# A change to a kernel

A Trainium2 kernel in Tile. Each change is traced through the code before it is run; then its result is given, and at the end why.

## The inputs

From the reference program:

~~~python
D_MODEL = 1024
BATCH = 1
SEQ = 128
DEPTH = 2
DEC_BATCH = 1
DEC_SEQ = 1024
PAST_LEN = 128
GRID_W = 64
N_MIXERS = 2
N_FNET = (DEPTH + 1) // 2
N_HGRN = DEPTH // 2
FNET_GROUPS = 4
FNET_GROUP_DIM = D_MODEL // FNET_GROUPS
HGRN_EXPAND = 128
HGRN_HEADS = D_MODEL // HGRN_EXPAND
HGRN_DK = HGRN_EXPAND
HGRN_DV = D_MODEL // HGRN_HEADS
CHUNK = 32
D_FF = 4 * D_MODEL
N_MOD = 6
EPS = 1e-6
POS_BASE = 10000.0
kernel_name = "hybrid_fnet_hgrn2_diffusion_step"
_drawn_inputs = setup_inputs
def setup_inputs(seed: int = 0) -> dict:
    key = jax.random.key(seed)
    ks = jax.random.split(key, 20)
    f32 = jnp.float32
    nrm = lambda k, s, sc: jax.random.normal(k, s, f32) * sc
    return {
        "x_prompt": nrm(ks[0], (BATCH, SEQ, D_MODEL), 1.0),
        "x_sample": nrm(ks[1], (DEC_BATCH, DEC_SEQ, D_MODEL), 1.0),
        "state_hgrn": nrm(ks[2], (DEC_BATCH, N_HGRN, 2, HGRN_HEADS, HGRN_DK, HGRN_DV), 0.5),
        "c": nrm(ks[3], (DEC_BATCH, D_MODEL), 1.0),
        "c_ctx": nrm(ks[4], (D_MODEL,), 1.0),
        "ada_w": nrm(ks[5], (DEPTH, D_MODEL, N_MOD * D_MODEL), 0.5 * D_MODEL ** -0.5),
        "ada_b": nrm(ks[6], (DEPTH, N_MOD * D_MODEL), 0.02),
        "norm_mix": 1.0 + nrm(ks[7], (DEPTH, D_MODEL), 0.05),
        "norm_mlp": 1.0 + nrm(ks[8], (DEPTH, D_MODEL), 0.05),
        "fnet_wo": nrm(ks[9], (N_FNET, D_MODEL, D_MODEL), D_MODEL ** -0.5),
        "hgrn_w_in": nrm(ks[10], (N_HGRN, D_MODEL, 5 * D_MODEL), D_MODEL ** -0.5),
        "hgrn_lb": nrm(ks[11], (2, DEPTH, D_MODEL), 1.0),
        "hgrn_norm": 1.0 + nrm(ks[12], (N_HGRN, HGRN_DV), 0.05),
        "hgrn_wo": nrm(ks[13], (N_HGRN, D_MODEL, D_MODEL), D_MODEL ** -0.5),
        "mlp_w1": nrm(ks[14], (DEPTH, D_MODEL, D_FF), D_MODEL ** -0.5),
        "mlp_w2": nrm(ks[15], (DEPTH, D_FF, D_MODEL), D_FF ** -0.5),
        "norm_final": 1.0 + nrm(ks[16], (D_MODEL,), 0.05),
    }
def setup_inputs(seed=0):
    import zlib
    import numpy as np
    out = dict(_drawn_inputs(seed))
    spreads = {}
    factors = {'state_hgrn': 8.0, 'hgrn_norm': 7.179}
    for name, (base, spread) in spreads.items():
        noise = np.random.default_rng([zlib.crc32(name.encode()), seed]).standard_normal(out[name].shape)
        drawn = base * np.exp(spread * noise) if base else spread * noise
        out[name] = __import__('jax').numpy.asarray(drawn.astype(out[name].dtype))
    for name, factor in factors.items():
        out[name] = (out[name] * factor).astype(out[name].dtype)
    return out
~~~

## The kernel

This version passes the check below. Parts that the changes do not touch are left out, as marked.

~~~python
import itertools
import math
from contextlib import ExitStack
import numpy as np
import concourse.bass as bass
import concourse.tile as tile
from concourse import mybir
F32 = mybir.dt.float32
F32R = mybir.dt.float32r
U8 = mybir.dt.uint8
BF16 = mybir.dt.bfloat16
AF = mybir.ActivationFunctionType
ALU = mybir.AluOpType
PSUM = bass.MemoryType.PSUM
DRAM = bass.MemoryType.DRAM
P = 128
D = 1024
KT = D // P
LS = 1024
LP = 128
T = LS + LP
CH = 384
NC = T // CH
GRID_W = 64
ROWS = LS // GRID_W
NF = 4 * D // P
FB = 4
NBLK = NF // FB
HEADS = 8
EPS = 1e-6
NX = 322
NY = 256
PASSES = ((0, 0), (0, 1), (1, 0))
def spans(c):
    a, b = c * CH, (c + 1) * CH
    out = []
    if a < LS:
        out.append((a, min(b, LS), 0))
    if b > LS:
        out.append((max(a, LS), b, 1))
    return out
def run_all(gen):
    for _ in gen:
        pass
class Net:
    def __init__(self, ctx, tc, io):
        self.tc, self.nc, self.io, self.ctx = tc, tc.nc, io, ctx
        self.n = 0
    def pool(self, name, bufs=1, **kw):
        kw.setdefault("reuse_waits", "tile")
        return self.tc.alloc_tile_pool(name=name, bufs=bufs, **kw)
    def t(self, pool, shape, dt, tag, bufs=None):
        self.n += 1
        return pool.tile(shape, dt, tag=tag, name=f"{tag}_{self.n}", bufs=bufs)
    def tmp(self, *shape):
        n = math.prod(shape)
        t = self.t(self.tp, [P, CH], F32, "tmp", 5)[:, 0:n]
        return t.rearrange("p (a b) -> p a b", b=shape[1]) if len(shape) > 1 else t
    def split(self, pool, src, shape, tag, bufs=None):
        nc = self.nc
        hi = self.t(pool, shape, F32R, tag + "h", bufs)
        lo = self.t(pool, shape, F32R, tag + "l", bufs)
        nc.scalar.copy(out=hi, in_=src)
        nc.vector.tensor_sub(out=lo, in0=src, in1=hi.bitcast(F32))
        return hi, lo
    def mm3(self, out, pairs, first=True, last=True):
        n = len(pairs) * 3
        i = 0
        for w, h in pairs:
            for a, b in PASSES:
                self.nc.tensor.matmul(out=out, lhsT=w[a], rhs=h[b], start=first and i == 0, stop=last and i == n - 1)
                i += 1
    def setup(self):
        nc, io = self.nc, self.io
        cp = self.cp = self.pool("const")
        self.ident = cp.tile([P, P], F32, name="ident")
        self.ones = cp.tile([P, P], F32, name="ones")
        self.nhalf = cp.tile([P, 16], F32, name="nhalf")
        self.vec = cp.tile([P, 5, KT], F32, name="vec")
        self.adab = cp.tile([P, 2, 6, KT], F32, name="adab")
        self.s = cp.tile([P, KT, 2], F32, name="s_silu")
        cc = cp.tile([P, KT, 2], F32, name="cc")
        sg = cp.tile([P, KT, 2], F32, name="cc_sig")
        nc.sync.dma_start(out=cc, in_=io["cc"])
        nc.sync.dma_start(out=self.ident, in_=io["ident"])
        nc.sync.dma_start(out=self.vec, in_=io["vec"])
        nc.sync.dma_start(out=self.adab, in_=io["adab"])
        nc.vector.memset(self.ones, 1.0)
        nc.vector.memset(self.nhalf, -0.5)
        nc.scalar.activation(out=sg, in_=cc, func=AF.Sigmoid)
        nc.vector.tensor_mul(out=self.s, in0=cc, in1=sg)
        self.mod = {}
        self.A = {}
    def cond_rows(self):
        nc = self.nc
        self.sb = self.cond.tile([P, 2, D], F32, name="s_rows")
        sg = self.t(self.rp, [P, D], F32, "ft2", 2)
        for b in range(2):
            nc.sync.dma_start(out=self.sb[:, b, :], in_=self.io["crow"][b:b + 1, :].partition_broadcast(P))
            nc.scalar.activation(out=sg, in_=self.sb[:, b, :], func=AF.Sigmoid)
            nc.vector.tensor_mul(out=self.sb[:, b, :], in0=self.sb[:, b, :], in1=sg)
    def mod_tile(self, layer, part):
        t = self.cp.tile([P, KT, 2], F32, name=f"mod{layer}_{part}")
        self.mod[layer, part] = t
        return t
    def add_bias(self, layer, part, ps):
        self.nc.vector.tensor_add(out=self.mod_tile(layer, part), in0=ps,
                                  in1=self.adab[:, layer, part, :].unsqueeze(2).broadcast_to([P, KT, 2]))
    def make_A(self, layer, part, g):
        A = self.cp.tile([P, KT, 2], F32, name=f"A{layer}_{part}")
        self.nc.vector.scalar_tensor_tensor(out=A, in0=self.mod[layer, part], scalar=1.0,
                                            in1=self.vec[:, g, :].unsqueeze(2).broadcast_to([P, KT, 2]),
                                            op0=ALU.add, op1=ALU.mult)
        self.A[layer, part] = A
    def bank(self):
        self.nb = getattr(self, "nb", 0) + 1
        return self.t(self.ps, [P, 512], F32, "zo"[self.nb % 2], 3)
    def ada_pe(self, layer, part, rawp):
        nc = self.nc
        rows = [self.bank() for _ in range(2)]
        for k in range(KT):
            w = self.t(rawp, [P, D], F32, "adaw", 3)
            nc.sync.dma_start(out=w, in_=self.io["ada0"][k * P:(k + 1) * P, part * D:(part + 1) * D])
            for i in range(2):
                nc.tensor.matmul(out=rows[i][0:2, :], lhsT=self.s[:, k, :], rhs=w[:, i * 512:(i + 1) * 512],
                                 start=k == 0, stop=k == KT - 1)
        ps = self.bank()[:, 0:2 * KT].rearrange("p (j b) -> p j b", b=2)
        for i in range(2):
            r = self.t(rawp, [2, 512], F32, "traw", 3)
            nc.scalar.copy(out=r, in_=rows[i][0:2, :])
            for j in range(4):
                nc.tensor.matmul(out=ps[:, 4 * i + j, :], lhsT=r[:, j * P:(j + 1) * P], rhs=self.ident[0:2, 0:2],
                                 start=True, stop=True)
        self.add_bias(layer, part, ps)
    def ada_dve(self, layer, part, rawp, junkp, bufs):
        nc = self.nc
        m = self.t(self.cp, [P, KT, 2], F32, "adaraw", 3)
        for j in range(KT):
            w = self.t(rawp, [P, D], F32, "adaw", bufs)
            nc.sync.dma_start(out=w, in_=self.io["ada1"][layer, part * KT + j])
            for b in range(2):
                jk = self.t(junkp, [P, D], BF16, "junk", 1)
                nc.vector.scalar_tensor_tensor(out=jk, in0=w, scalar=1.0, in1=self.sb[:, b, :], op0=ALU.mult,
                                               op1=ALU.mult, accum_out=m[:, j, b:b + 1])
            if j < KT - 1:
                yield
        self.add_bias(layer, part, m)
        yield
    def fnet(self):
        nc, io = self.nc, self.io
        xp = self.xp = self.pool("x")
        self.tp = self.pool("tmp")
        rp = self.rp = self.pool("fraw")
        ep = self.pool("eo")
        self.cond = self.pool("cond", side="right")
        uvp = self.pool("uv", side="right")
        self.ps = self.pool("ps", space=PSUM)
        er = self.t(rp, [ROWS, D // 2], F32, "traw", 3)
        sel = self.t(self.tp, [ROWS, LS], F32, "nacc", 1)
        ec = rp.tile([P, D // 2], F32, name="ec")
        nc.sync.dma_start(out=er, in_=io["er"])
        nc.sync.dma_start(out=sel, in_=io["sel"])
        nc.sync.dma_start(out=ec, in_=io["ec"])
        ms = self.cp.tile([P, 10], F32, name="ms")
        rs = self.cp.tile([P, 10], F32, name="rs")
        nrs = self.cp.tile([P, 10], F32, name="nrs")
        tabs = {"te": [], "to": []}
        def load_tab(nm, i):
            r = self.t(rp, [P, 512], F32, "traw", 3)
            nc.sync.dma_start(out=r, in_=io[nm][i])
            tabs[nm].append(self.split(uvp, r, [P, 512], "tab", 4))
        def stats(i, x):
            jk = self.t(rp, [P, D], BF16, "junk", 1)
            nc.scalar.activation(out=jk, in_=x, func=AF.Square, accum_out=ms[:, i:i + 1])
        def rstd(sl):
            nc.vector.tensor_scalar(out=rs[:, sl], in0=ms[:, sl], scalar1=1.0 / D, scalar2=EPS,
                                    op0=ALU.mult, op1=ALU.add)
            nc.gpsimd.tensor_tensor(out=rs[:, sl], in0=rs[:, sl], in1=self.nhalf[:, 0:sl.stop - sl.start], op=ALU.pow)
            nc.vector.tensor_scalar(out=nrs[:, sl], in0=rs[:, sl], scalar1=-1.0, scalar2=None, op0=ALU.mult)
        uv = {"u": [], "v": []}
        halves = []
        def half(nm, sc, i):
            f = self.t(rp, [P, D], F32, "ft2", 2)
            nc.vector.scalar_tensor_tensor(out=f, in0=halves[i][1], scalar=sc[:, 2 * i + 1:2 * i + 2],
                                           in1=halves[i][0], op0=ALU.mult, op1=ALU.add)
            uv[nm].append(self.split(uvp, f, [P, D], nm, 4))
        for i in range(4):
            xs = []
            for o, j in ((0, i), (1, i + 4)):
                x = self.t(xp, [P, D], F32, f"x{2 * i + o}")
                nc.sync.dma_start(out=x, in_=io["xtok"][j * P:(j + 1) * P, :])
                pe = self.t(self.ps, [P, 512], F32, "m", 2)
                nc.tensor.matmul(out=pe, lhsT=sel[:, j * P:(j + 1) * P], rhs=er, start=True, stop=True)
                nc.vector.tensor_add(out=x[:, 0:512], in0=x[:, 0:512], in1=pe)
                nc.vector.tensor_add(out=x[:, 512:D], in0=x[:, 512:D], in1=ec)
                stats(2 * i + o, x)
                xs.append(x)
            load_tab("te", i)
            rstd(slice(2 * i, 2 * i + 2))
            un = xs[0]
            nc.scalar.activation(out=un, in_=xs[0], func=AF.Copy, scale=rs[:, 2 * i:2 * i + 1])
            halves.append((un, xs[1]))
            half("u", rs, i)
        self.ada_pe(0, 1, rp)
        self.make_A(0, 1, 0)
        for i in range(4):
            half("v", nrs, i)
        A = self.A[0, 1]
        pn = self.t(self.tp, [P, D], F32, "nacc", 1)
        nc.sync.dma_start(out=pn, in_=io["xtok"][LS:T, :])
        stats(8, pn)
        rstd(slice(8, 9))
        nc.vector.tensor_scalar(out=pn, in0=pn, scalar1=rs[:, 8:9], scalar2=None, op0=ALU.mult)
        tp = rp.tile([P, P], F32, name="tp")
        nc.sync.dma_start(out=tp, in_=io["tp"])
        csr = self.t(rp, [P, 2, 2, P], F32, "traw", 3)
        nc.sync.dma_start(out=csr, in_=io["cs"])
        cs2 = []
        for e in range(2):
            hi, lo = (self.t(self.tp, [P, 2, P], F32R, "tmp", 5) for _ in "hl")
            nc.scalar.copy(out=hi, in_=csr[:, e])
            nc.vector.tensor_sub(out=lo, in0=csr[:, e], in1=hi.bitcast(F32))
            cs2.append((hi, lo))
        altr = self.t(rp, [P, KT, 4], F32, "traw", 3)
        nc.sync.dma_start(out=altr, in_=io["alt"])
        alt = rp.tile([P, KT, 4], F32R, name="alt")
        nc.scalar.copy(out=alt, in_=altr)
        for i in range(4):
            load_tab("to", i)
        wraw = []
        for g in range(4):
            ab = []
            for q, nm in enumerate(("wf", "wr")):
                t = self.t(xp, [P, D], F32, f"x{2 * g + q}")
                nc.sync.dma_start(out=t, in_=io[nm][g])
                ab.append(t)
            wraw.append(ab)
        def scaled_split(dst, sl, src, sc):
            nc.scalar.activation(out=dst[0][:, sl], in_=src, func=AF.Copy, scale=sc)
            nc.vector.scalar_tensor_tensor(out=dst[1][:, sl], in0=src, scalar=sc, in1=dst[0][:, sl].bitcast(F32),
                                           op0=ALU.mult, op1=ALU.subtract)
        def put(dst, sl, src):
            nc.scalar.copy(out=dst[0][:, sl], in_=src)
            nc.vector.tensor_sub(out=dst[1][:, sl], in0=src, in1=dst[0][:, sl].bitcast(F32))
        def zero(t, sl):
            nc.vector.memset(t[0][:, sl].bitcast(F32), 0.0)
            nc.vector.memset(t[1][:, sl].bitcast(F32), 0.0)
        def zt(tag):
            return [self.t(ep, [P, NX], F32R, tag + s, 2) for s in "hl"]
        E = {}
        We, Wo = [], []
        EARLY = 5
        def transform(xy, src, tab, N):
            alt_ps = self.t(self.ps, [P, 512], F32, "m", 2)
            pss = {}
            def acc(j, i):
                if i == 0:
                    pss[j] = self.bank()
                self.mm3(pss[j], [([w[:, j * P:(j + 1) * P] for w in uv[src][i]], tabs[tab][i])], i == 0, i == 3)
            if xy == "X":
                for i in range(4):
                    for j in range(EARLY):
                        acc(j, i)
            pq = {}
            for j in range(KT):
                if j not in pss:
                    for i in range(4):
                        acc(j, i)
                ps = pss[j]
                Ps, Qs = zt("P"), zt("Q")
                pq[j] = (Ps, Qs)
                a0, a1 = A[:, j, 0:1], A[:, j, 1:2]
                if xy == "X":
                    pp = self.t(self.ps, [P, 512], F32, "m", 2)[:, 0:P]
                    nc.tensor.matmul(out=pp, lhsT=pn[:, j * P:(j + 1) * P], rhs=tp, start=True, stop=True)
                    scaled_split(Ps, slice(0, 257), ps[:, 0:257], a0)
                    scaled_split(Ps, slice(257, 322), pp[:, 0:65], a1)
                    scaled_split(Qs, slice(1, 256), ps[:, 257:512], a0)
                    scaled_split(Qs, slice(258, 321), pp[:, 65:128], a1)
                    zero(Qs, slice(0, 1))
                    zero(Qs, slice(256, 258))
                    zero(Qs, slice(321, 322))
                else:
                    scaled_split(Ps, slice(0, 256), ps[:, 0:256], a0)
                    scaled_split(Qs, slice(0, 256), ps[:, 256:512], a0)
                for b in range(2):
                    nc.tensor.matmul(out=alt_ps[0:4, 0:N], lhsT=alt[:, j, :], rhs=Ps[b][:, 0:N],
                                     start=j == 0 and b == 0, stop=j == KT - 1 and b == 1)
                next(ada)
                if xy == "Y":
                    if j == 1:
                        shift()
                    if j == 3:
                        self.ada_pe(0, 2, rp)
                if j % 2 == 1:
                    g = j // 2
                    for e in range(2):
                        pe = self.bank()
                        self.mm3(pe[:, 0:N], [([cs[:, q, :] for cs in cs2[e]],
                                               [h[:, 0:N] for h in pq[2 * g + q][e]]) for q in range(2)])
                        NE = N + 2 if xy == "X" and e == 0 else N
                        E[xy, e, g] = [self.t(ep, [P, NE], F32R, f"E{xy}{e}{s}", 4) for s in "hl"]
                        put(E[xy, e, g], slice(0, N), pe[:, 0:N])
            E[xy, "alt"] = [self.t(ep, [4, N + 2 if xy == "X" else N], F32R, f"Ea{xy}{s}") for s in "hl"]
            put(E[xy, "alt"], slice(0, N), alt_ps[0:4, 0:N])
        ada = itertools.chain(*(self.ada_dve(0, part, rp, rp, 3) for part in (0, 3, 4)))
        def shift():
            shL = self.cp.tile([P, KT, 2], F32, name="shL")
            for b, L in ((0, LS), (1, LP)):
                nc.vector.tensor_scalar(out=shL[:, :, b], in0=self.mod[0, 0][:, :, b], scalar1=math.sqrt(L),
                                        scalar2=None, op0=ALU.mult)
            shs = self.split(self.cp, shL, [P, KT, 2], "shs")
            for g in range(4):
                pe = self.bank()
                self.mm3(pe[:, 0:2], [([cs[:, q, :] for cs in cs2[0]], [h[:, 2 * g + q, :] for h in shs])
                                      for q in range(2)])
                put(E["X", 0, g], slice(NX, NX + 2), pe[:, 0:2])
            pe = self.bank()
            for j in range(KT):
                for b in range(2):
                    nc.tensor.matmul(out=pe[0:4, 0:2], lhsT=alt[:, j, :], rhs=shs[b][:, j, :],
                                     start=j == 0 and b == 0, stop=j == KT - 1 and b == 1)
            put(E["X", "alt"], slice(NX, NX + 2), pe[0:4, 0:2])
        self.cond_rows()
        transform("X", "u", "te", NX)
        for a, b in wraw:
            e = self.t(rp, [P, D], F32, "ft2", 2)
            nc.vector.tensor_add(out=e, in0=b, in1=a)
            We.append(self.split(uvp, e, [P, D], "u", 4))
            nc.vector.tensor_sub(out=b, in0=b, in1=a)
        transform("Y", "v", "to", NY)
        for g, (a, b) in enumerate(wraw):
            Wo.append(self.split(uvp, b, [P, D], "v", 4))
        w1 = self.t(rp, [4, D], F32, "ft2", 2)
        nc.sync.dma_start(out=w1, in_=io["w128"])
        W128 = [self.split(uvp, w1[:, q * 512:(q + 1) * 512], [4, 512], "tab", 4) for q in range(2)]
        erT = self.t(rp, [P, 4, ROWS], F32, "traw", 3)
        ecT = self.t(rp, [P, 4, GRID_W], F32, "traw", 3)
        nc.sync.dma_start(out=erT, in_=io["erT"])
        nc.sync.dma_start(out=ecT, in_=io["ecT"])
        self.x = []
        for d in range(KT):
            x = self.t(xp, [P, T], F32, f"x{d}")
            self.x.append(x)
            nc.sync.dma_start(out=x, in_=io["xT"][d])
            v = x[:, 0:LS].rearrange("p (r c) -> p r c", c=GRID_W)
            if d < 4:
                e = erT[:, d, :].unsqueeze(2).broadcast_to([P, ROWS, GRID_W])
            else:
                e = ecT[:, d - 4, :].unsqueeze(1).broadcast_to([P, ROWS, GRID_W])
            nc.vector.tensor_add(out=v, in0=v, in1=e)
        gt = self.mod[0, 2]
        self.new_acc()
        for d in range(KT):
            x = self.x[d]
            dsl = slice(d * P, (d + 1) * P)
            w128 = [w[:, d % 4 * P:(d % 4 + 1) * P] for w in W128[d // 4]]
            def cols(start, step, n):
                return bass.AP(x.tensor, x.offset + start, ap=[list(x.ap[0]), [step, n]])
            pa, bg = {}, {}
            g0, g1 = gt[:, d, 0:1], gt[:, d, 1:2]
            for xy, N in (("X", NX), ("Y", NY)):
                pa[xy], pb = self.bank(), self.bank()
                bg[xy] = self.tmp(N)
                NE = N + 2 if xy == "X" else N
                self.mm3(pa[xy][:, 0:NE], [([w[:, dsl] for w in We[g]], E[xy, 0, g]) for g in range(4)]
                         + [(w128, E[xy, "alt"])])
                self.mm3(pb[:, 0:N], [([w[:, dsl] for w in Wo[g]], E[xy, 1, g]) for g in range(4)])
                n0 = min(N, 257)
                nc.scalar.activation(out=bg[xy][:, 0:n0], in_=pb[:, 0:n0], func=AF.Copy, scale=g0)
                if N > n0:
                    nc.scalar.activation(out=bg[xy][:, n0:N], in_=pb[:, n0:N], func=AF.Copy, scale=g1)
            for q, (sc, col) in enumerate(((g0, 0), (g1, LS))):
                xv = x[:, col:col + 1]
                nc.vector.scalar_tensor_tensor(out=xv, in0=pa["X"][:, NX + q:NX + q + 1], scalar=sc, in1=xv,
                                               op0=ALU.mult, op1=ALU.add)
            for xy, a, b, start, step, sc, op in (
                ("X", 0, 257, 0, 2, g0, ALU.add), ("X", 1, 256, LS - 2, -2, g0, ALU.subtract),
                ("X", 257, 322, LS, 1, g1, ALU.add), ("X", 258, 321, T - 1, -1, g1, ALU.subtract),
                ("Y", 0, 256, 1, 2, g0, ALU.add), ("Y", 0, 256, LS - 1, -2, g0, ALU.subtract),
            ):
                xv = cols(start, step, b - a)
                nc.vector.scalar_tensor_tensor(out=xv, in0=pa[xy][:, a:b], scalar=sc, in1=xv, op0=ALU.mult, op1=ALU.add)
                nc.vector.tensor_tensor(out=xv, in0=xv, in1=bg[xy][:, a:b], op=op)
            self.square(d, range(NC))
            next(ada)
        self.make_A(0, 4, 2)
        mk = self.t(rp, [P, 7, P], F32, "adaw", 3)
        nc.sync.dma_start(out=mk, in_=io["mask"])
        self.mask = self.cp.tile([P, 7, P], U8, name="mask")
        nc.vector.tensor_copy(out=self.mask, in_=mk)
        self.gn = self.cp.tile([P, 1], F32, name="gn")
        nc.sync.dma_start(out=self.gn, in_=io["gn"])
        self.lower_bounds()
        uvp.release()
        ep.release()
        rp.release()
    def new_acc(self):
        self.nacc = self.t(self.tp, [P, T], F32, "nacc", 1)
    def square(self, d, chunks):
        nc = self.nc
        for c in chunks:
            cs = slice(c * CH, (c + 1) * CH)
            if d == 0:
                nc.scalar.activation(out=self.nacc[:, cs], in_=self.x[d][:, cs], func=AF.Square)
            else:
                sq = self.tmp(CH)
                nc.scalar.activation(out=sq, in_=self.x[d][:, cs], func=AF.Square)
                nc.vector.tensor_add(out=self.nacc[:, cs], in0=self.nacc[:, cs], in1=sq)
    def rms(self, c):
        nc = self.nc
        n = CH // P
        ps = self.t(self.ps, [P, 512], F32, "m", 2)
        for i in range(n):
            a = c * CH + i * P
            nc.tensor.matmul(out=ps[:, i:i + 1], lhsT=self.nacc[:, a:a + P], rhs=self.ones[:, 0:1],
                             start=True, stop=True)
        m = self.t(self.tp, [P, n], F32, "nms", 2)
        r = self.t(self.tp, [P, n], F32, "nrs", 2)
        nc.vector.tensor_scalar(out=m, in0=ps[:, 0:n], scalar1=1.0 / D, scalar2=EPS, op0=ALU.mult, op1=ALU.add)
        nc.gpsimd.tensor_tensor(out=r, in0=m, in1=self.nhalf[:, 0:n], op=ALU.pow)
        dg = self.tmp(n, P)
        nc.vector.tensor_tensor(out=dg, in0=self.ident.unsqueeze(1).broadcast_to([P, n, P]),
                                in1=r.unsqueeze(2).broadcast_to([P, n, P]), op=ALU.mult)
        rb = self.t(self.ps, [P, 512], F32, "m", 2)
        nc.tensor.matmul(out=rb[:, 0:CH], lhsT=self.ones, rhs=dg.rearrange("p a b -> p (a b)"), start=True, stop=True)
        return rb[:, 0:CH]
    def norm_h(self, c, A, sh):
        nc = self.nc
        rb = self.rms(c)
        hi = self.t(self.hp, [P, KT, CH], F32R, f"hh{c}", 1)
        lo = self.t(self.hp, [P, KT, CH], F32R, f"hl{c}", 1)
        for d in range(KT):
            t = self.tmp(CH)
            for a, b, q in spans(c):
                l = slice(a - c * CH, b - c * CH)
                nc.vector.scalar_tensor_tensor(out=t[:, l], in0=self.x[d][:, a:b], scalar=A[:, d, q:q + 1],
                                               in1=rb[:, l], op0=ALU.mult, op1=ALU.mult)
                nc.scalar.activation(out=hi[:, d, l], in_=t[:, l], func=AF.Identity, bias=sh[:, d, q:q + 1])
                nc.vector.scalar_tensor_tensor(out=lo[:, d, l], in0=t[:, l], scalar=sh[:, d, q:q + 1],
                                               in1=hi[:, d, l].bitcast(F32), op0=ALU.add, op1=ALU.subtract)
        self.h[c] = (hi, lo)
    def unit(self, src, pool=None, bufs=2):
        raw = self.t(self.wp, [P, KT, P], F32, "raw", 2)
        self.nc.sync.dma_start(out=raw, in_=src)
        return self.split(pool or self.wp, raw, [P, KT, P], "w", bufs)
    def residual(self, ps, c, d, gt):
        for a, b, q in spans(c):
            xs = self.x[d][:, a:b]
            self.nc.vector.scalar_tensor_tensor(out=xs, in0=ps[:, a - c * CH:b - c * CH], scalar=gt[:, d, q:q + 1],
                                                in1=xs, op0=ALU.mult, op1=ALU.add)
    def mlp(self, layer, before_block, after_chunk):
        nc, io = self.nc, self.io
        wp = self.pool(f"mlp{layer}")
        gt = self.mod.get((layer, 5))
        for blk in range(NBLK):
            a = {}
            for f in range(FB):
                w = self.unit(io["w1"][layer, blk * FB + f])
                for c in range(NC):
                    z = self.t(self.ps, [P, 512], F32, "z", 3)[:, 0:CH]
                    self.mm3(z, [([q[:, k, :] for q in w], [q[:, k, :] for q in self.h[c]]) for k in range(KT)])
                    r = self.tmp(CH)
                    nc.scalar.activation(out=r, in_=z, func=AF.Relu)
                    s = self.tmp(CH)
                    nc.scalar.activation(out=s, in_=r, func=AF.Square)
                    a[f, c] = self.split(wp, s, [P, CH], "a", FB * NC)
            before_block(blk)
            gt = self.mod[layer, 5]
            def w2(d, pool=wp, bufs=2):
                raw = self.t(wp, [P, FB, P], F32, "raw2", 2)
                nc.sync.dma_start(out=raw, in_=io["w2"][layer, blk, d])
                w = self.t(pool, [P, 2, FB, P], F32R, "w2", bufs)
                nc.scalar.copy(out=w[:, 0], in_=raw)
                nc.vector.tensor_sub(out=w[:, 1], in0=raw, in1=w[:, 0].bitcast(F32))
                return w[:, 0], w[:, 1]
            def out(w, d, c):
                o = self.t(self.ps, [P, 512], F32, "o", 3)[:, 0:CH]
                self.mm3(o, [([q[:, f, :] for q in w], a[f, c]) for f in range(FB)])
                self.residual(o, c, d, gt)
# ... lines 481 to 485 left out
            else:
                self.new_acc()
                lp = self.pool(f"last{layer}", side="right")
                ws = [w2(d) if d < 2 else w2(d, lp, 6) for d in range(KT)]
                for c in range(NC):
# ... lines 491 to 496 left out
    def hgrn(self, xd, after_chunk):
        nc, io = self.nc, self.io
        sp = self.pool("hs")
        pp = self.ps
        NK = T // P
        lb, olb = self.lb, self.olb
        mask, gn = self.mask, self.gn
        hs = self.h
        def project(h, part):
            w = self.unit(io["win"][part, h])
            for c in range(NC):
                z = self.t(pp, [P, 512], F32, "z", 3)[:, 0:CH]
                self.mm3(z, [([q[:, k, :] for q in w], [q[:, k, :] for q in hs[c]]) for k in range(KT)])
                yield slice(c * CH, (c + 1) * CH), z
        def sig(z):
            s = self.tmp(CH)
            nc.scalar.activation(out=s, in_=z, func=AF.Sigmoid)
            return s
        def heads_in(h):
            F = self.t(sp, [P, 2, T], F32, "F0", 1)
            for part, row, dr in ((1, 1, 0), (2, 0, 1)):
                for cs, z in project(h, part):
                    s = sig(z)
                    nc.vector.tensor_scalar(out=F[:, row, cs], in0=s, scalar1=olb[:, dr, h:h + 1],
# ... lines 521 to 526 left out
            for cs, z in project(h, 4):
                s = sig(z)
                nc.vector.scalar_tensor_tensor(out=gs[:, cs], in0=s, scalar=gn[:, 0:1], in1=z,
                                               op0=ALU.mult, op1=ALU.mult)
            return F, q, gs
        def values(h):
            vT = self.t(sp, [P, T], F32, "vT", 1)
            for cs, z in project(h, 3):
                v = self.tmp(CH)
                nc.scalar.copy(out=v, in_=z)
                pt = self.t(pp, [P, 512], F32, "m", 2)[:, 0:CH]
                for i in range(CH // P):
                    nc.tensor.transpose(out=pt[:, i * P:(i + 1) * P], in_=v[:, i * P:(i + 1) * P], identity=self.ident)
                nc.scalar.copy(out=vT[:, cs], in_=pt)
            return vT
        def levels(F, q):
            QK = self.t(sp, [P, 4, T], F32, "QK", 1)
# ... lines 544 to 548 left out
            sT = self.t(sp, [P, NK, P], F32, "sT", 1)
            part = list(QK.ap[0])
            def view(base, B, c=None):
                np_, off = (T // (2 * B), 0) if c is None else (P // (2 * B), c * P)
                ap = [part, [2 * B, np_], [T + B, 2]]
                if B > 1:
                    ap.append([1, B])
                return bass.AP(QK.tensor, QK.offset + base + off, ap=ap)
            def scores(lhs, rhs, done):
                for g in range(NK // 3):
                    ps = self.t(pp, [P, 4, P], F32, "o", 3)[:, 0:3, :]
                    for i in range(3):
                        nc.tensor.matmul(out=ps[:, i, :], lhsT=lhs(3 * g + i), rhs=rhs(3 * g + i), start=True, stop=True)
                    done(slice(3 * g, 3 * g + 3), ps)
            scores(lambda c: ks[:, 0, c * P:(c + 1) * P], lambda c: q[:, c * P:(c + 1) * P],
                   lambda sl, ps: nc.scalar.copy(out=sT[:, sl, :], in_=ps))
            lev = 0
            B = 1
            Fl = F
            while B < P:
                m = mask[:, lev, :].unsqueeze(1).broadcast_to([P, 3, P])
                V = self.t(self.tp, [P, T], F32, "nacc", 1)
# ... lines 571 to 574 left out
                scores(lambda c: V[:, c * P:(c + 1) * P], lambda c: view(0, B, c),
                       lambda sl, ps: nc.vector.copy_predicated(out=sT[:, sl, :], mask=m, data=ps))
                n = T // B
                fp = list(Fl.ap[0])
                for base, f0, fs in ((2 * T, n + 1, -(n + 1)), (0, 1, n - 1)):
                    kv = view(base, B)
                    ap = [fp, [2, n // 2], [fs, 2]]
                    if B > 1:
                        ap.append([0, B])
                    fv = bass.AP(Fl.tensor, Fl.offset + f0, ap=ap)
                    nc.vector.tensor_tensor(out=kv, in0=kv, in1=fv, op=ALU.mult)
# ... lines 586 to 590 left out
                lev += 1
            return QK, sT, Fl
        def finish(h, QK, sT, Fl, gs, vT, started):
            kT = self.t(sp, [P, 2, T], F32, "kT", 1)
            for dr in (1, 0):
                for g in range(NK // 3):
                    pt = self.t(pp, [P, 512], F32, "m", 2)[:, 0:CH]
                    for i in range(3):
                        c = 3 * g + i
                        ins = nc.tensor.transpose(out=pt[:, i * P:(i + 1) * P], in_=QK[:, 2 + dr, c * P:(c + 1) * P],
                                            identity=self.ident)
                        started.append(ins.ins)
                    nc.scalar.copy(out=kT[:, dr, g * CH:(g + 1) * CH], in_=pt)
            def upd(dr, c):
                u = self.t(pp, [P, 512], F32, "m", 2)[:, 0:P]
                cs = slice(c * P, (c + 1) * P)
                nc.tensor.matmul(out=u, lhsT=kT[:, dr, cs], rhs=vT[:, cs], start=True, stop=True)
                return u
            for dr in range(2):
                u = upd(dr, NK - 1)
# ... lines 611 to 622 left out
            for g in range(NK // 3):
# ... lines 624 to 650 left out
                nc.vector.tensor_mul(out=oT[:, cs], in0=gs[:, cs], in1=pt)
            return oT
        gt = self.mod[1, 2]
        oTs = []
        F, q, gs = heads_in(0)
        vT = values(0)
        for h in range(HEADS - 1):
# ... lines 658 to 660 left out
            started = []
            oTs.append(finish(h, *st, *cur, started))
            with self.tc.issue_after(started[0]):
                vT = values(h + 1)
        st = levels(F, q)
        oTs.append(finish(HEADS - 1, *st, gs, vT, []))
        oh = [[self.t(self.hp, [P, KT, CH], F32R, f"h{s}{c}", 1) for s in "hl"] for c in range(NC)]
        def take(h):
            for c in range(NC):
                cs = slice(c * CH, (c + 1) * CH)
                nc.scalar.copy(out=oh[c][0][:, h, :], in_=oTs[h][:, cs])
                nc.vector.tensor_sub(out=oh[c][1][:, h, :], in0=oTs[h][:, cs], in1=oh[c][0][:, h, :].bitcast(F32))
            self.x[h] = self.t(self.xp, [P, T], F32, f"x{h}")
            nc.sync.dma_start(out=self.x[h], in_=xd[h])
        def wo(w, d, c, ks):
            z = self.t(pp, [P, 512], F32, "z", 3)[:, 0:CH]
            self.mm3(z, [([q[:, i, :] for q in w], [q[:, k, :] for q in oh[c]]) for i, k in ks])
            self.residual(z, c, d, gt)
# ... lines 679 to 681 left out
        EARLY = 4
        for d in range(EARLY):
            w = self.unit(io["who"][d])
            for c in range(NC):
# ... lines 686 to 689 left out
        w7 = self.unit(io["who7"])
        ws = {d: self.unit(io["who"][d], op, KT - EARLY) for d in range(EARLY, KT)}
        self.new_acc()
        for c in range(NC):
            for d in range(KT):
                if d < EARLY:
                    wo(w7, d, c, [(d, HEADS - 1)])
                else:
# ... lines 698 to 701 left out
    def run(self, stop=None):
# ... lines 703 to 708 left out
        for c in range(NC):
            self.norm_h(c, self.A[0, 4], self.mod[0, 3])
        ap = self.pool("ada", side="right")
        def ada(blk):
            if blk == 0:
                run_all(self.ada_dve(0, 5, ap, ap, 2))
            if blk < 6:
                run_all(self.ada_dve(1, blk, ap, ap, 2))
                if blk == 1:
                    self.make_A(1, 1, 1)
                if blk == 4:
                    self.make_A(1, 4, 3)
            if blk == NBLK - 1:
                ap.release()
                self.cond.release()
        self.mlp(0, ada, lambda c: self.norm_h(c, self.A[1, 1], self.mod[1, 0]))
        dp = self.pool("spill", space=DRAM)
        xd = [dp.tile([P, T], F32, name=f"xd{d}") for d in range(KT)]
# ... lines 727 to 729 left out
        def final(c):
            cs = slice(c * CH, (c + 1) * CH)
            rb = self.rms(c)
            for d in range(KT):
                y = self.tmp(CH)
                nc.vector.scalar_tensor_tensor(out=y, in0=self.x[d][:, cs], scalar=self.vec[:, 4, d:d + 1], in1=rb,
                                               op0=ALU.mult, op1=ALU.mult)
                nc.sync.dma_start(out=io["yT"][d][:, cs], in_=y)
        self.mlp(1, lambda b: None, final)
        dp.release()
        self.ps.release()
        hp.release()
        self.wp.release()
# ... lines 743 to 745 left out
    def lower_bounds(self):
        nc, cp = self.nc, self.cp
        l = cp.tile([P, 2, 2, HEADS], F32, name="lbraw")
        nc.sync.dma_start(out=l, in_=self.io["lb"])
        a, b = l[:, :, 0, :], l[:, :, 1, :]
        mk = lambda n: cp.tile([P, 2, HEADS], F32, name=n)
        m, s, self.lb, self.olb = mk("lbm"), mk("lbs"), mk("lb"), mk("olb")
        nc.vector.tensor_tensor(out=m, in0=a, in1=b, op=ALU.max)
        e = cp.tile([P, 2, 2, HEADS], F32, name="lbe")
# ... lines 755 to 764 left out
def tables():
# ... lines 766 to 768 left out
    m = np.arange(256)
    for nm, k in (("te", 2 * m), ("to", 2 * m + 1)):
        ph = 2 * np.pi * ((l[:, None] * k[None, :]) % LS) / LS
        w = np.concatenate([np.cos(ph), np.sin(ph)], 1)
        if nm == "te":
            w[:, 256] = np.cos(np.pi * l)
        t[nm] = f(w.reshape(4, P, 512) / math.sqrt(LS))
# ... lines 776 to 791 left out
    def emb(n):
        ph = np.arange(n, dtype=np.float32)[:, None] * omega[None, :]
        return np.concatenate([np.sin(ph.astype(np.float64)), np.cos(ph.astype(np.float64))], 1)
    er, ec = emb(ROWS), emb(GRID_W)
    t["er"] = f(er)
# ... lines 797 to 802 left out
    for lev in range(7):
        B = 1 << lev
        mk.append((i[:, None] // (2 * B) == i[None, :] // (2 * B)) & (i[:, None] // B != i[None, :] // B))
    t["mask"] = np.ascontiguousarray(np.stack(mk, 1).astype(np.float32))
    return t
def layout(i):
    i = {k: np.asarray(v) for k, v in i.items()}
# ... lines 810 to 834 left out
    a.update(tables())
    return {k: np.ascontiguousarray(v) for k, v in a.items()}
OUTS = {"yT": (KT, P, T), "new_state": (2, HEADS, P, P)}
def build(nc, arrays, stop=None):
    io = {k: nc.dram_tensor("in_" + k, v.shape, mybir.dt.from_np(v.dtype), kind="ExternalInput").ap()
          for k, v in arrays.items()}
    for k, s in OUTS.items():
        io[k] = nc.dram_tensor("out_" + k, s, F32, kind="ExternalOutput").ap()
    with tile.TileContext(nc) as tc, ExitStack() as ctx:
        Net(ctx, tc, io).run(stop)
def kernel(**inputs):
    import concourse.bacc as bacc
    from concourse.bass_utils import run_bass_kernel_spmd
    arrays = layout(inputs)
    nc = bacc.Bacc("TRN2", target_bir_lowering=False, num_devices=1, dynamic_dma_scratch_size=1024)
    build(nc, arrays)
    r = run_bass_kernel_spmd(nc, [{"in_" + k: v for k, v in arrays.items()}], core_ids=[0])
    got = r.results[0]
    y = got["out_yT"].reshape(D, T).T
    y_sample = np.ascontiguousarray(y[None, :LS])
    y_prompt = np.ascontiguousarray(y[None, LS:])
    return y_prompt, y_sample, got["out_new_state"].reshape(1, 1, 2, HEADS, P, P)
~~~

## The check

Each version is built for the chip and then run in the instruction-level simulator with its race detector on. The run must end, and the outputs must be finite and agree with the reference within bounds. A version can fail by a data race, a semaphore race, a deadlock, NaN or inf, wrong values, a read of memory that it has not written, or a refusal by the build. The simulator fills memory that was never written with NaN and refuses most reads of bytes that still belong to an earlier tile. Tile gives a tile its slot at its first write; tiles of one tag take their slots in the order in which the code first writes them, while other ready work may be reordered; a deadlock over slots is found when the kernel is built.

## Change 1, to the kernel above

~~~diff
--- before.py
+++ after.py
@@ -124,6 +124,8 @@
             for i in range(2):
                 nc.tensor.matmul(out=rows[i][0:2, :], lhsT=self.s[:, k, :], rhs=w[:, i * 512:(i + 1) * 512],
                                  start=k == 0, stop=k == KT - 1)
+            if k < KT - 1:
+                yield
         ps = self.bank()[:, 0:2 * KT].rearrange("p (j b) -> p j b", b=2)
         for i in range(2):
             r = self.t(rawp, [2, 512], F32, "traw", 3)
@@ -132,6 +134,7 @@
                 nc.tensor.matmul(out=ps[:, 4 * i + j, :], lhsT=r[:, j * P:(j + 1) * P], rhs=self.ident[0:2, 0:2],
                                  start=True, stop=True)
         self.add_bias(layer, part, ps)
+        yield
     def ada_dve(self, layer, part, rawp, junkp, bufs):
         nc = self.nc
         m = self.t(self.cp, [P, KT, 2], F32, "adaraw", 3)
@@ -201,7 +204,7 @@
             nc.scalar.activation(out=un, in_=xs[0], func=AF.Copy, scale=rs[:, 2 * i:2 * i + 1])
             halves.append((un, xs[1]))
             half("u", rs, i)
-        self.ada_pe(0, 1, rp)
+        run_all(self.ada_pe(0, 1, rp))
         self.make_A(0, 1, 0)
         for i in range(4):
             half("v", nrs, i)
@@ -286,12 +289,13 @@
                 for b in range(2):
                     nc.tensor.matmul(out=alt_ps[0:4, 0:N], lhsT=alt[:, j, :], rhs=Ps[b][:, 0:N],
                                      start=j == 0 and b == 0, stop=j == KT - 1 and b == 1)
-                next(ada)
+                for a in ada[xy]:
+                    next(a)
                 if xy == "Y":
                     if j == 1:
                         shift()
-                    if j == 3:
-                        self.ada_pe(0, 2, rp)
+                    if j % 2 == 0:
+                        fold(j // 2)
                 if j % 2 == 1:
                     g = j // 2
                     for e in range(2):
@@ -303,7 +307,13 @@
                         put(E[xy, e, g], slice(0, N), pe[:, 0:N])
             E[xy, "alt"] = [self.t(ep, [4, N + 2 if xy == "X" else N], F32R, f"Ea{xy}{s}") for s in "hl"]
             put(E[xy, "alt"], slice(0, N), alt_ps[0:4, 0:N])
-        ada = itertools.chain(*(self.ada_dve(0, part, rp, rp, 3) for part in (0, 3, 4)))
+        ada = {"X": [self.ada_pe(0, 0, rp)], "Y": [self.ada_dve(0, 3, rp, rp, 3), self.ada_pe(0, 2, rp)]}
+        def fold(g):
+            a, b = wraw[g]
+            e = self.t(rp, [P, D], F32, "ft2", 2)
+            nc.vector.tensor_add(out=e, in0=b, in1=a)
+            We.append(self.split(uvp, e, [P, D], "u", 4))
+            nc.vector.tensor_sub(out=b, in0=b, in1=a)
         def shift():
             shL = self.cp.tile([P, KT, 2], F32, name="shL")
             for b, L in ((0, LS), (1, LP)):
@@ -321,13 +331,8 @@
                     nc.tensor.matmul(out=pe[0:4, 0:2], lhsT=alt[:, j, :], rhs=shs[b][:, j, :],
                                      start=j == 0 and b == 0, stop=j == KT - 1 and b == 1)
             put(E["X", "alt"], slice(NX, NX + 2), pe[0:4, 0:2])
+        transform("X", "u", "te", NX)
         self.cond_rows()
-        transform("X", "u", "te", NX)
-        for a, b in wraw:
-            e = self.t(rp, [P, D], F32, "ft2", 2)
-            nc.vector.tensor_add(out=e, in0=b, in1=a)
-            We.append(self.split(uvp, e, [P, D], "u", 4))
-            nc.vector.tensor_sub(out=b, in0=b, in1=a)
         transform("Y", "v", "to", NY)
         for g, (a, b) in enumerate(wraw):
             Wo.append(self.split(uvp, b, [P, D], "v", 4))
@@ -350,6 +355,7 @@
                 e = ecT[:, d - 4, :].unsqueeze(1).broadcast_to([P, ROWS, GRID_W])
             nc.vector.tensor_add(out=v, in0=v, in1=e)
         gt = self.mod[0, 2]
+        ada4 = self.ada_pe(0, 4, rp)
         self.new_acc()
         for d in range(KT):
             x = self.x[d]
@@ -383,7 +389,7 @@
                 nc.vector.scalar_tensor_tensor(out=xv, in0=pa[xy][:, a:b], scalar=sc, in1=xv, op0=ALU.mult, op1=ALU.add)
                 nc.vector.tensor_tensor(out=xv, in0=xv, in1=bg[xy][:, a:b], op=op)
             self.square(d, range(NC))
-            next(ada)
+            next(ada4)
         self.make_A(0, 4, 2)
         mk = self.t(rp, [P, 7, P], F32, "adaw", 3)
         nc.sync.dma_start(out=mk, in_=io["mask"])
~~~

### Trace

1. Hunks in order.
 - `ada_pe` gains `if k < KT - 1: yield` and a last `yield`. Its two `rows` banks (tags z/o, 3 slots each) now live across the caller's steps.
 - `run_all(self.ada_pe(0, 1, rp))` drains that generator at once.
 - In `transform`, `for a in ada[xy]: next(a)` replaces `next(ada)`. `fold(j // 2)` on even j of Y replaces the atomic `ada_pe(0, 2)` at j == 3.
 - `ada` becomes a dict: X steps `ada_pe(0, 0)`, Y steps `ada_dve(0, 3)` and `ada_pe(0, 2)`.
 - `fold` takes over the We construction (tags ft2, uh, ul) and the in-place b - a.
 - `cond_rows` moves between X and Y.
 - `ada4 = self.ada_pe(0, 4, rp)` is stepped in the final loop over d.

2. Generator counts. `ada_pe` yields for k = 0..6, which is 7 yields, plus one after `add_bias`, making 8. Each transform has 8 values of j, so the eighth `next`, at j = 7, runs k = 7, the transposition and the bias, and stops at the last yield. There is no StopIteration. `ada_dve` also yields 8 times. The final loop has 8 trips for ada4. The counts close.

3. Parity of `bank()`. The first call gives nb = 1, and `"zo"[1]` is o; even nb is z. `self.ps` is made in `fnet`, and the printed uses before it are tag m, so counting starts there. `ada_pe(0, 1)` takes 1 (o), 2 (z) and 3 (o), all drained before X. In X the early loop `for i in range(4): for j in range(EARLY): acc(j, i)` with EARLY = 5 opens pss[0] = 4 (z), pss[1] = 5 (o), pss[2] = 6 (z), pss[3] = 7 (o), pss[4] = 8 (z). All five are open together, because the i = 0 trip writes all five. Tag z is full with pss 0, 2, 4, and tag o holds pss 1 and 3.

4. X, j = 0. The four `scaled_split` calls read pss[0] and pp; pss[0] can then be released. `next(a)` starts `ada_pe(0, 0)`: `rows = [self.bank() for _ in range(2)]` is 9 (o) and 10 (z), and k = 0 writes both. Bank 9 takes the third o slot, and 10 takes the z slot of pss[0]. Tag z now holds pss[2], pss[4] and rows[1]; tag o holds pss[1], pss[3] and rows[0].

5. X, j = 1. pss[1] is read and released. `next(a)` runs k = 1 into the same rows. Then j % 2 == 1 and g = 0. For e = 0, `pe = self.bank()` is 11 (o) and takes the slot of pss[1]. For e = 1 it is 12 (z). Question: which z slot does it get? The candidates are pss[2], pss[4] and rows[1], so one of them must be released first.

6. Can pss[2] be released before bank 12 is written? Its readers are the j = 2 splits, including `scaled_split(Qs, slice(1, 256), ps[:, 257:512], a0)`. That Qs comes from `zt("Q")`, which is `self.t(ep, [P, NX], F32R, tag + s, 2)`: two slots each for Qh and Ql. They hold Qs of j = 0 and j = 1. The reader of those is the e = 1 `mm3`, through `h[:, 0:N] for h in pq[2 * g + q][e]` with q = 0, 1, and its output is bank 12. So Qs of j = 2 waits for the matmuls into bank 12, bank 12 waits for pss[2], and pss[2] waits for Qs of j = 2. pss[4] is worse: its reader needs Qs of j = 4, which is later in the same tag.

7. Can rows[1] be released early by reordering? The ada matmuls for k = 1..7 need only `adaw` loads and `self.s`, so other ready work could run ahead. Release also needs `nc.scalar.copy(out=r, in_=rows[i][0:2, :])` with r in tag `traw`, 3 slots. Before it in that tag come the four raws of `load_tab("to", i)`. Each is freed by its split into tag `tab`, 4 slots for hi and 4 for lo, and those are occupied by the four te pairs. The te pairs are read until `acc(7, i)`. In X, acc(5), acc(6) and acc(7) open their banks after bank 12: j = 3 takes 13 (o) and 14 (z), then j = 5 takes 15 (o). The last te reader, acc(7), takes a bank still later. Suspicion: could acc(7) run before bank 12? At j = 5, bank 15 is o, acc(6) at j = 6 is bank 18 (z), after 16 (z) and 17 (o) of j = 5, and acc(7) is bank 19 (o).

8. Bank 19 is an o bank, so order within tag z alone does not forbid it. Tag o must then advance through 13, 15 and 17 first. Bank 13 accumulates from Ps of j = 2 and 3. Bank 17 accumulates from Qs of j = 4 and 5 (e = 1), which follow Qs of j = 2 in tag Q and so cannot be written while bank 12 is blocked. Hence acc(7) also lies behind bank 12. The `traw` route closes back into the same cycle, and rows[1] stays held.

9. Could rows[1] be written after bank 12 instead? Tiles of one tag get their first write in code order, and rows[1] at k = 0 precedes bank 12. This exit is closed too.

10. Check against the earlier version. There X stepped `ada_dve`, which takes no bank, so j = 1 took 9 (o) and 10 (z), and 10 fell on the slot of pss[0]. The count agrees with that code passing: the added pair of held banks is precisely what removes the slot.

11. Remaining places, briefly. `fold(0)` at Y j = 0 reads wraw, which was loaded earlier, and tag u is free once X's acc(7) has read it. `shift()` at Y j = 1 uses `self.mod[0, 0]`, which `ada_pe(0, 0)` has fully traced by X j = 7. `cond_rows` before Y precedes the first `ada_dve`, which reads `self.sb`. `gt = self.mod[0, 2]` is made at Y j = 7. Operands are unchanged in kind: matmul to PSUM, ScalarE reading PSUM. The final loop holds two banks of ada4 while each d takes four, two per tag, so one slot per tag would be short only until the preceding readers finish; this does not come first anyway.

12. Weighing. The cycle of steps 5 to 9 holds on every schedule: bank 12, pss[2], Qs of j = 2, and back to bank 12. It is a wait on tile slots, found when the kernel is built, before any value exists. Nothing else found comes earlier. The forecast is a deadlock over the z slots.

Verdict before the run: it deadlocks (chance of passing: 4 in 100).

### Result

The version deadlocked.

~~~text
DeadlockException: Deadlock detected!
Tile tabh_85_333 (needed by I-335, InstTensorCopy from kernel.py::63) is waiting for a slot of tag 'tabh' of pool 'uv' (bufs=4); all of that tag's slots are held by tabh_10_122, tabh_22_154, tabh_34_186, tabh_46_218.
Tile uh_207_840 (needed by I-842, InstTensorCopy from kernel.py::63) is waiting for a slot of tag 'uh' of pool 'uv' (bufs=4); all of that tag's slots are held by uh_13_132, uh_25_164, uh_37_196, uh_49_228.
Tile vh_317_1268 (needed by I-1270, InstTensorCopy from kernel.py::63) is waiting for a slot of tag 'vh' of pool 'uv' (bufs=4); all of that tag's slots are held by vh_65_285, vh_68_291, vh_71_297, vh_74_303.
Tile traw_93_349 (needed by I-350, InstDMACopy from kernel.py::173) is waiting for a slot of tag 'traw' of pool 'fraw' (bufs=3); all of that tag's slots are held by traw_84_331, traw_87_337, traw_90_343.
Tile Qh_132_515 (needed by I-527, InstMemset from kernel.py::249) is waiting for a slot of tag 'Qh' of pool 'eo' (bufs=2); all of that tag's slots are held by Qh_112_439, Qh_120_467.
Tile Ql_133_516 (needed by I-528, InstMemset from kernel.py::250) is waiting for a slot of tag 'Ql' of pool 'eo' (bufs=2); all of that tag's slots are held by Ql_113_440, Ql_121_468.
Tile m_140_543 (needed by I-544, InstMatmult from kernel.py::278) is waiting for a slot of tag 'm' of pool 'ps' (bufs=2); all of that tag's slots are held by m_104_371, m_134_517.
Tile z_127_502 (needed by I-503, InstMatmult from kernel.py::71) is waiting for a slot of tag 'z' of pool 'ps' (bufs=3); all of that tag's slots are held by z_107_380, z_109_388, z_116_460.
Tile ft2_267_1090 (needed by I-1091, InstTensorTensor from kernel.py::314) is waiting for a slot of tag 'ft2' of pool 'fraw' (bufs=2); all of that tag's slots are held by ft2_206_838, ft2_240_995.
Tile o_154_613 (needed by I-614, InstMatmult from kernel.py::71) is waiting for a slot of tag 'o' of pool 'ps' (bufs=3); all of that tag's slots are held by o_108_384, o_115_459, o_142_565.
[cut]
~~~

## Trying a fix

Steps 5 to 9 found it: `z_127_502` is bank 12, its holders `z_107_380`, `z_109_388`, `z_116_460` are pss[2], pss[4], rows[1]; `Qh_132_515` is Qs of j = 2. The message is cut. One fewer early z bank frees the slot and keeps `ada_pe` interleaved.

~~~diff
--- before.py
+++ after.py
@@ -253,5 +253,5 @@
         E = {}
         We, Wo = [], []
-        EARLY = 5
+        EARLY = 4
         def transform(xy, src, tab, N):
             alt_ps = self.t(self.ps, [P, 512], F32, "m", 2)
~~~

With four early banks, rows become banks 8 (z) and 9 (o). Bank 10 takes pss[0]'s slot and bank 11 takes pss[1]'s. Every later X bank follows a released one, so acc(7) frees the te tables before `traw` is needed. Y keeps at most two live per tag; the final loop reaches three, pa X, pa Y and a row, which fits. A fault hidden behind the build remains the main risk. Chance of passing: 90 in 100.

The patched version passed the check.

The run confirms that four early accumulators leave room for the held row banks, in X, in Y and in the loop over d; it was not run on a chip. The patch cures the fault. The accumulator of j = 4, which was the fifth early one, now opens at j = 4. All the hunks of the change stay. The run does not show that `EARLY = 4` is the only value that works, nor that this line is the only place to mend.

## Why change 1 failed

A tile that a generator holds across its yields counts as a held slot at every first write of its tag until its last read. When all slots of a tag are held, at least one holder must be able to free its slot without needing, directly or through other tags, the tile that waits for that slot. The check's slot rule and the code's `bufs` decide this. Before the change, X stepped `ada_dve`, which sums with `accum_out` into SBUF and holds no bank.

On a chip. The build stops while the instructions are being ordered, so no program exists and nothing reaches a chip.

The trace in hindsight. Steps 5, 6, 8 and 9 decided it, and they hold. Step 8 is borne out by the message: `o_154_613` is bank 15, the bank of acc(5), and it is still waiting, so acc(7) was never reached.

Step 11 counts the loop over d loosely. Within one d no slot is short, because the fullest tag holds pa X, pa Y and one row, which is three tiles in three slots; only the tiles that follow wait for the preceding readers. The patched version leaves that loop and the total count of banks unchanged, and it passed.

To carry over. When tiles are held across the steps of a loop that takes further tiles of the same tags, number the tiles of each tag in order and check that some holder can free a slot for the next one, following its readers through the other tags.
